# A change to a kernel

A Trainium2 kernel in raw Bass. Each change is traced through the code before it is run; then its result is given, and at the end why.

## The inputs

From the reference program:

~~~python
D_MODEL = 1024
BATCH = 1
SEQ = 512
DEPTH = 2
HEAD_DIM = 64
ROT_DIM = HEAD_DIM // 4
ROPE_THETA = 500000.0
A_HEADS = (D_MODEL // 2) // (2 * HEAD_DIM)
B_HEADS = (D_MODEL // 2) // HEAD_DIM
KV_LORA = D_MODEL // 4
IDX_HEADS = 4
IDX_DIM = 64
TOPK_MAX = 256
QBLOCK = 128
C_WIDTH = D_MODEL // 2
CONV_W = 3
POOL_WINDOWS = (2, 4, 8, 16)
POOL_WIDTH = D_MODEL // 2
POOL_GROUP = POOL_WIDTH // len(POOL_WINDOWS)
MEM_LEN = 256
X_HEADS = 4
X_HEAD_DIM = D_MODEL // 8
D_FF = 4 * D_MODEL
EPS = 1e-6
N_EVEN = (DEPTH + 1) // 2
N_ODD = DEPTH // 2
EVEN_SPLITS = (A_HEADS * 2 * HEAD_DIM, A_HEADS * 2 * HEAD_DIM, A_HEADS * 2 * HEAD_DIM,
               B_HEADS * HEAD_DIM, KV_LORA, IDX_HEADS * IDX_DIM, IDX_DIM, IDX_HEADS)
EVEN_IN = sum(EVEN_SPLITS)
ODD_SPLITS = (C_WIDTH, C_WIDTH, C_WIDTH, POOL_WIDTH)
ODD_IN = sum(ODD_SPLITS)
DEPTH_2 = 1
CHUNK = 64
D_MIX = D_MODEL
GROUP_W = D_MIX // 4
SB_HEADS = 4
SB_HEAD_DIM = GROUP_W // SB_HEADS
SB_BLOCK = 128
RG_BLOCKS = 4
def setup_inputs(seed=0):
    out = dict(first_inputs(seed))
    for name, value in second_inputs(seed + 1).items():
        if name != "x":
            out[name + "_2"] = value
    return out
def setup_inputs(seed=0):
    import zlib
    import numpy as np
    out = dict(_drawn_inputs(seed))
    spreads = {}
    factors = {'g_xattn': 4.033,
     'gq_x': 4.012,
     'gk_x': 3.884,
     'gq_b': 3.889,
     'gk_b': 3.334,
     'norm_ffn_g_2': 2.744}
    for name, (base, spread) in spreads.items():
        noise = np.random.default_rng([zlib.crc32(name.encode()), seed]).standard_normal(out[name].shape)
        drawn = base * np.exp(spread * noise) if base else spread * noise
        out[name] = __import__('jax').numpy.asarray(drawn.astype(out[name].dtype))
    for name, factor in factors.items():
        out[name] = (out[name] * factor).astype(out[name].dtype)
    return out
~~~

## The kernel

This version passes the check below. Parts that the changes do not touch are left out, as marked.

~~~python
from contextlib import ExitStack
import concourse.bass as bass
from concourse import mybir
ALU = mybir.AluOpType
ACT = mybir.ActivationFunctionType
AX = mybir.AxisListType.X
F32 = mybir.dt.float32
I32 = mybir.dt.int32
U32 = mybir.dt.uint32
F32R = mybir.dt.float32r
BF16 = mybir.dt.bfloat16
P = 128
D = 1024
S = 512
KT = D // P
# ... lines 16 to 24 left out
class Signal:
    def __init__(self, k, name):
        self.sem = k.ctx.enter_context(k.nc.semaphore(name))
        self.base = 0
    def at(self, n):
        return self.base + n
    def passed(self, n):
        self.base += n
class Chain:
    def __init__(self, k, name):
        self.sem = k.ctx.enter_context(k.nc.semaphore(name))
        self.count = 0
    def step(self, eng, ins):
        self.count += 1
        ins.then_inc(self.sem, 1)
        eng.wait_ge(self.sem, self.count)
# ... lines 41 to 43 left out
def cut(weight, row0, ktiles, col0, cols):
    rows = weight[row0:row0 + ktiles * P, col0:col0 + cols]
    return Unit(rows.rearrange("(k p) n -> p k n", p=P), ktiles, cols)
class Parts:
# ... lines 48 to 54 left out
    def round(self, act):
        return act.activation(self.high, self.whole, ACT.Copy)
    def rest(self, dve):
        return dve.tensor_tensor(self.low, self.whole, self.high.bitcast(F32), ALU.subtract)
def parts_of(k, whole, ctx):
    high, low = (k.sb(name, list(whole.shape), F32R, ctx=ctx) for name in ("high_parts", "low_parts"))
    every = tuple(slice(None) for _ in whole.shape)
    return Parts(whole[every], high[every], low[every])
def products_of(a, b):
    return [(a.high, b.high), (a.high, b.low), (a.low, b.high)]
class Core:
    def __init__(self, nc, ctx, ins, out):
        self.nc, self.ctx, self.ins, self.out = nc, ctx, ins, out
        self.tensors = 0
        self.x = self.sb("x_residual", [P, TT, D])
        self.hT = self.sb("hT", [P, KT, S])
# ... lines 71 to 75 left out
        self.psum = ctx.enter_context(nc.psum_tensor("psum", [P, 8, 512], F32))
        self.rows = nc.dram_tensor("expert_rows", [BLOCKS, P, D], F32, kind="Internal").ap()
        self.rows_cleared = ctx.enter_context(nc.semaphore("rows_cleared"))
        self.loaded = Signal(self, "weights_loaded")
        self.unit_rounded = Signal(self, "unit_rounded")
        self.unit_split = Signal(self, "unit_split")
        self.input_rounded = Signal(self, "input_rounded")
        self.input_split = Signal(self, "input_split")
        self.bank_full = Signal(self, "bank_full")
        self.bank_free = Signal(self, "bank_free")
        self.small_loaded = Signal(self, "small_loaded")
# ... lines 87 to 104 left out
        self.pe_made = Signal(self, "pe_made")
        self.dve_made = Signal(self, "dve_made")
        self.act_made = Signal(self, "act_made")
        self.pool_made = Signal(self, "pool_made")
# ... lines 109 to 115 left out
        self.units = weight_units(ins)
        self.consumed = 0
        self.used_at = {}
    def sb(self, name, shape, dtype=F32, ctx=None):
        self.tensors += 1
        return (ctx or self.ctx).enter_context(self.nc.sbuf_tensor(f"{name}_{self.tensors}", shape, dtype))
    def col(self, name, i, n=1):
        r, at = self.place[name]
        return self.cols[:, r, at + i:at + i + n]
    def block(self):
        return self.nc.Block(no_gpsimd_drain=True)
# ... lines 127 to 130 left out
    def unit(self, u):
# ... lines 132 to 135 left out
    def load_unit(self, sp, u):
        if u < len(self.units):
            if u >= 1:
                sp.wait_ge(self.unit_split.sem, u)
            sp.dma_start(self.unit(u).whole, self.units[u].source).then_inc(self.loaded.sem, 16)
    def round_unit(self, act, u):
        if u < len(self.units):
            act.wait_ge(self.loaded.sem, 16 * (u + 1))
            if u >= 2:
                act.wait_ge(self.bank_full.sem, self.used_at[u - 2])
            self.unit(u).round(act).then_inc(self.unit_rounded.sem, 1)
    def rest_of_unit(self, dve, u):
        if u < len(self.units):
            dve.wait_ge(self.unit_rounded.sem, u + 1)
            self.unit(u).rest(dve).then_inc(self.unit_split.sem, 1)
def weight_units(ins):
    units = []
    def columns(weight, widths, row0=0, ktiles=KT):
        at = 0
        for w in widths:
            units.append(cut(weight, row0, ktiles, at, w))
            at += w
    def cross(i):
        columns(ins["wq_x"][i], [512])
        columns(ins["wkv_x"][i], [512, 512])
        columns(ins["wo_x"][i], [1024], ktiles=4)
    def mlp(i):
        for part in range(MLP_PARTS + 1):
            if part < MLP_PARTS:
                units.append(cut(ins["w_up"][i], 0, KT, part * 512, 512))
            if part >= 1:
                units.append(cut(ins["w_down"][i], (part - 1) * 512, 4, 0, 1024))
    w = ins["w_in_e"][0]
    units.append(cut(w, 0, KT, INDEX, EVEN_WIDTH - INDEX))
    units.append(cut(w, 0, KT, LATENT, INDEX - LATENT))
    units.append(cut(w, 0, KT, 0, 512))
    units.append(cut(ins["w_kv_up_b"][0], 0, 2, 0, 1024))
    for at in (512, 1536, 1024):
        units.append(cut(w, 0, KT, at, 512))
# ... lines 175 to 181 stand in the diff
    columns(ins["w_in_2"][0], SECOND_UNITS)
    columns(ins["w_out_2"][0], [512, 512])
    return units
MLP_PARTS = 8
LATENT, INDEX, EVEN_WIDTH = 2048, 2304, 2628
SECOND_UNITS = [512, 256, 512, 512, 512, 256, 512, 260]
def project(k, jobs, evacuate, inputs=()):
    total = 0
    for job in jobs:
        total += len(job["banks"])
        k.used_at[job["unit"]] = k.bank_full.at(total)
    units = sorted({job["unit"] for job in jobs})
    first_job = {u: min(j for j, job in enumerate(jobs) if job["unit"] == u) for u in units}
    tiles = [x[:, c] for x in inputs for c in range(x.shape[1])]
    with k.block() as block:
        @block.sync
        def _(sp):
            for u in units:
                k.load_unit(sp, u + 2)
        @block.scalar
        def _(act):
            for tile in tiles:
                tile.round(act).then_inc(k.input_rounded.sem, 1)
            for u in units:
                k.round_unit(act, u + 1)
        @block.tensor
        def _(pe):
            n = 0
            split = 0
            for j, job in enumerate(jobs):
                pe.wait_ge(k.unit_split.sem, job["unit"] + 1)
                for b, (products, width) in enumerate(job["banks"]):
                    if n >= 8:
                        pe.wait_ge(k.bank_free.sem, k.bank_free.at(n - 7))
                    bank = k.psum[0:products[0][0].shape[-1], n % 8, 0:width]
                    for i, (lhsT, rhs) in enumerate(products):
                        needs = job.get("inputs_before", 0) + i + 1
                        if inputs and needs > split:
                            split = needs
                            pe.wait_ge(k.input_split.sem, k.input_split.at(split))
                        parts = products_of(lhsT, rhs)
                        for m, (a, c) in enumerate(parts):
                            ins = pe.matmul(bank, a, c, start=(i == 0 and m == 0),
                                            stop=(i == len(products) - 1 and m == len(parts) - 1))
                    ins.then_inc(k.bank_full.sem, 1)
                    n += 1
        @block.vector
        def _(dve):
            for i, tile in enumerate(tiles):
                dve.wait_ge(k.input_rounded.sem, k.input_rounded.at(i + 1))
                tile.rest(dve).then_inc(k.input_split.sem, 1)
            n = 0
            for j, job in enumerate(jobs):
                if first_job[job["unit"]] == j:
                    k.rest_of_unit(dve, job["unit"] + 1)
                for b, (products, width) in enumerate(job["banks"]):
                    dve.wait_ge(k.bank_full.sem, k.bank_full.at(n + 1))
                    bank = k.psum[0:products[0][0].shape[-1], n % 8, 0:width]
                    evacuate(dve, j, b, bank).then_inc(k.bank_free.sem, 1)
                    n += 1
    k.input_rounded.passed(len(tiles))
    k.input_split.passed(len(tiles))
    k.bank_full.passed(total)
    k.bank_free.passed(total)
    k.consumed = units[-1] + 1
def token_banks(k, u, hT, tiles=TT, col0=0, cols=None):
    w = k.unit(u)
# ... lines 249 to 252 left out
def feature_banks(k, u, hT, col0=0, cols=None):
    w = k.unit(u)
    cols = cols or w.shape[2]
    kt = w.shape[1]
    return [([(w[:, c, col0 + m:col0 + min(m + P, cols)], hT[:, c, :]) for c in range(kt)], hT.shape[2])
            for m in range(0, cols, P)]
# ... lines 259 to 281 left out
        def _(act):
            for j, (sources, dst, gain) in enumerate(jobs):
                if j % 2 == 1:
                    act.wait_ge(k.turned.sem, k.turned.at(j + 1))
                    bank = k.psum[0:dst.shape[0], j % 8, 0:dst.shape[1]]
                    act.activation(dst, bank, ACT.Copy, scale=1.0 if gain is None else gain)\
                       .then_inc(k.turned_odd.sem, 1)
# ... lines 289 to 291 left out
def row_norm(k, x, tiles, y, ctx):
    width = x.shape[2]
# ... lines 294 to 298 left out
        def _(act):
            for t in range(tiles):
                act.activation(y[:, t, :], x[:, t, :], ACT.Square, accum_out=ss[:, t:t + 1])\
                   .then_inc(k.squares.sem, 1)
            act.wait_ge(k.squares.sem, k.squares.at(tiles))
            act.activation(rms[:, :], ss[:, :], ACT.Sqrt, bias=k.eps[:, 0:1], scale=1.0 / width)\
               .then_inc(k.roots.sem, 1)
        @block.vector
        def _(dve):
            dve.wait_ge(k.roots.sem, k.roots.at(1))
            dve.reciprocal(rstd[:, :], rms[:, :]).then_inc(k.rstd.sem, 1)
            dve.wait_ge(k.rstd.sem, k.rstd.at(1))
            for t in range(tiles):
                dve.tensor_scalar(y[:, t, :], x[:, t, :], rstd[:, t:t + 1], None, ALU.mult)\
                   .then_inc(k.normalised.sem, 1)
# ... lines 314 to 317 left out
def norm_and_turn(k, x, tiles, gain, dst, y=None):
    with ExitStack() as ctx:
# ... lines 320 to 324 left out
        with k.block() as block:
            @block.scalar
            def _(act):
# ... lines 328 to 337 left out
                for c in range(1, KT, 2):
                    act.wait_ge(k.turned.sem, k.turned.at(c + 1))
                    act.activation(dst[:, c, 0:tiles * P], k.psum[:, c, 0:tiles * P], ACT.Copy,
                                   scale=gain[:, c:c + 1]).then_inc(k.turned_odd.sem, 1)
# ... lines 342 to 354 left out
            def _(pe):
                for t in range(tiles):
                    pe.wait_ge(k.normalised.sem, k.normalised.at(t + 1))
                    for c in range(KT):
                        ins = pe.transpose(k.psum[:, c, t * P:(t + 1) * P], y[:, t, c * P:(c + 1) * P],
                                           k.ident[:, :])
                        if t == tiles - 1:
                            ins.then_inc(k.turned.sem, 1)
# ... lines 363 to 372 left out
def project_out(k, mixT, ktiles=KT):
# ... lines 374 to 435 left out
    bank = k.psum[:, 6 + u % 2, first:first + out.shape[-1]]
# ... lines 437 to 440 left out
def attention(k, units, scale, neg_lambda=None, probs=None):
# ... lines 442 to 453 left out
            def _(pe):
                attention_products(k, pe, units, probs, attnT, comps)
# ... lines 456 to 505 left out
def dense_bank(k, pe, products, width, n, ring, split=False):
    if n >= ring:
        pe.wait_ge(k.bank_free.sem, k.bank_free.at(n - ring + 1))
    bank = k.psum[0:products[0][0].shape[-1], n % ring, 0:width]
    for i, (lhsT, rhs) in enumerate(products):
        if split:
            pe.wait_ge(k.input_split.sem, k.input_split.at(i + 1))
# ... lines 513 to 516 left out
    ins.then_inc(k.bank_full.sem, 1)
class TileNorm:
# ... lines 519 to 525 left out
    def square_and_root(self, act, t, added):
        k = self.k
        act.wait_ge(k.bank_free.sem, added)
# ... lines 529 to 535 left out
    def scale(self, dve, t):
# ... lines 537 to 567 left out
    def passed(self):
        k = self.k
        for signal in (k.squares, k.roots, k.rstd, k.normalised, k.turned_even, k.turned_odd):
            signal.passed(TT)
        k.turned.passed(2 * TT)
def out_and_norm(k, mixT, ktiles, gain, dst):
    BANKS = 6
    u = k.consumed
    with ExitStack() as ctx:
        mix = parts_of(k, mixT, ctx)
        norm = TileNorm(k, ctx, gain, dst)
        if ktiles == KT:
            banks = [(u + half, t, half, token_banks(k, u + half, mix)[t]) for half in range(2) for t in range(TT)]
        else:
            banks = [(u, t, half, token_banks(k, u, mix, col0=half * 512, cols=512)[t])
                     for t in range(TT) for half in range(2)]
        units = sorted({b[0] for b in banks})
        for unit in units:
            k.used_at[unit] = k.bank_full.at(max(n for n, b in enumerate(banks) if b[0] == unit) + 1)
        added = {t: k.bank_free.at(n + 1) for n, (_, t, half, _) in enumerate(banks) if half == 1}
        with k.block() as block:
            @block.sync
            def _(sp):
                for unit in units:
                    k.load_unit(sp, unit + 2)
            @block.tensor
            def _(pe):
                for n, (unit, t, half, (products, width)) in enumerate(banks):
                    pe.wait_ge(k.unit_split.sem, unit + 1)
                    dense_bank(k, pe, products, width, n, BANKS, n == 0)
                    if half == 1 and t >= 1:
                        norm.turn(pe, t - 1)
                norm.turn(pe, TT - 1)
            @block.scalar
            def _(act):
                for c in range(ktiles):
                    mix[:, c].round(act).then_inc(k.input_rounded.sem, 1)
# ... lines 605 to 612 left out
            def _(dve):
                for c in range(ktiles):
                    dve.wait_ge(k.input_rounded.sem, k.input_rounded.at(c + 1))
                    mix[:, c].rest(dve).then_inc(k.input_split.sem, 1)
                for n, (unit, t, half, (products, width)) in enumerate(banks):
                    if n == 0 or banks[n - 1][0] != unit:
                        k.rest_of_unit(dve, unit + 1)
                    dve.wait_ge(k.bank_full.sem, k.bank_full.at(n + 1))
                    x = k.x[:, t, half * 512:half * 512 + 512]
                    dve.tensor_tensor(x, k.psum[:, n % BANKS, 0:width], x, ALU.add).then_inc(k.bank_free.sem, 1)
# ... lines 623 to 632 left out
        k.consumed = units[-1] + 1
def mlp(k, i, gain, clear_rows=False):
    BANKS = 6
# ... lines 636 to 643 left out
        k.used_at[u] = k.bank_full.at(total)
    with ExitStack() as ctx:
# ... lines 646 to 659 left out
        with k.block() as block:
            @block.gpsimd
            def _(pool):
                if clear_rows:
                    pool.memset(zero[:, :, :], 0.0).then_inc(k.pool_made.sem, 1)
            @block.sync
            def _(sp):
                for u, _, _ in order:
                    k.load_unit(sp, u + 2)
                if clear_rows:
                    sp.wait_ge(k.rows_cleared, 16 * len(order))
            @block.tensor
            def _(pe):
                for u, is_up, j in order:
# ... lines 674 to 678 left out
                    banks = {(t, half): token_banks(k, u, hidden[j % 2], col0=half * 512, cols=512)[t]
# ... lines 680 to 758 left out
        k.consumed = order[-1][0] + 1
def heads_norm(k, groups):
    with ExitStack() as ctx:
# ... lines 762 to 771 left out
        with k.block() as block:
            @block.vector
            def _(dve):
# ... lines 775 to 778 left out
                for g, (x, out, gain) in enumerate(groups):
# ... lines 780 to 782 left out
                    scale = inv[:, spans[g]].rearrange("p (t h) -> p t h", t=t).unsqueeze(3)
# ... lines 784 to 790 left out
            def _(act):
# ... lines 792 to 795 left out
                for g, (x, out, gain) in enumerate(groups):
# ... lines 797 to 799 left out
                    act.activation(rms[:, spans[g]], ss[:, spans[g]], ACT.Sqrt, bias=k.eps[:, 0:1],
                                   scale=1.0 / x.shape[3]).then_inc(k.roots.sem, 1)
# ... lines 802 to 825 left out
    ins, nc = k.ins, k.nc
# ... lines 827 to 834 left out
        at = 0
# ... lines 836 to 869 left out
            def _(sp):
                k.load_unit(sp, 0)
                sp.wait_ge(k.pool_made.sem, k.pool_made.at(1))
                for dst, src in vectors[1::2]:
                    sp.dma_start(dst, src).then_inc(k.small_loaded.sem, 16)
                k.load_unit(sp, 1)
# ... lines 876 to 939 left out
        def _(dve):
            g_sub = k.col("g_sub_a", 0)
            k.dve.step(dve, dve.tensor_scalar(g_sub, g_sub, 1.0 - lam_init, None, ALU.mult))
# ... lines 943 to 949 left out
def cross(k, i):
    with ExitStack() as ctx:
# ... lines 952 to 956 left out
                def _(act):
                    act.dma_start(mem[:, :, :], k.ins["mem"][0].rearrange("(t p) d -> p t d", p=P))\
                       .then_inc(k.small_loaded.sem, 16)
            with k.block() as block:
                @block.scalar
                def _(act):
                    act.wait_ge(k.small_loaded.sem, k.small_loaded.at(16))
# ... lines 964 to 969 left out
        outs = [q, kk, v]
        projection = ctx.enter_context(ExitStack())
        tokens = parts_of(k, k.hT, projection)
        memory = parts_of(k, memT, projection)
        project(k, [{"unit": u, "banks": token_banks(k, u, tokens)},
                    {"unit": u + 1, "banks": token_banks(k, u + 1, memory, tiles=MEM // P), "inputs_before": KT},
                    {"unit": u + 2, "banks": token_banks(k, u + 2, memory, tiles=MEM // P), "inputs_before": KT}],
# ... lines 977 to 1005 left out
class EvenSignals:
    def __init__(self, k, ctx):
        def signal(what):
            return ctx.enter_context(k.nc.semaphore(f"even_{what}"))
# ... lines 1010 to 1027 left out
def even_projections(k, ctx, proj, kvb, unselected):
# ... lines 1029 to 1031 left out
    for unit, total in zip(range(u, u + 7), (4, 8, 12, 20, 24, 28, 32)):
        k.used_at[unit] = k.bank_full.at(total)
    E = EvenSignals(k, ctx)
    tokens = parts_of(k, k.hT, ctx)
# ... lines 1036 to 1059 left out
    with k.block() as block:
        @block.sync
        def _(sp):
            for unit in range(u, u + 7):
                k.load_unit(sp, unit + 2)
        @block.tensor
        def _(pe):
            def unit_banks(unit, n, tiles=range(TT), split=False):
                pe.wait_ge(k.unit_split.sem, unit + 1)
                banks = token_banks(k, unit, tokens)
# ... lines 1070 to 1099 left out
            pe.wait_ge(k.unit_split.sem, kv_u + 1)
            for half in range(2):
                banks = token_banks(k, kv_u, latent, col0=half * 512, cols=512)
# ... lines 1103 to 1111 left out
        def _(act):
            def evacuate(n, dst):
                act.wait_ge(k.bank_full.sem, k.bank_full.at(n + 1))
                act.activation(dst, bank(n, dst.shape[-1]), ACT.Copy).then_inc(k.bank_free.sem, 1)
            def square_heads(g):
                act.wait_ge(k.bank_free.sem, k.bank_free.at((12, 16, 24, 28)[g]))
# ... lines 1118 to 1122 left out
            def root_heads(g):
                act.wait_ge(E.summed, g + 1)
                act.activation(ss[:, g], ss[:, g], ACT.Sqrt, bias=k.eps[:, 0:1], scale=1.0 / 64).then_inc(E.rooted, 1)
# ... lines 1126 to 1131 left out
            for c in range(KT):
                tokens[:, c].round(act).then_inc(k.input_rounded.sem, 1)
            k.round_unit(act, ckv_u)
            for t in range(TT):
                act.wait_ge(k.bank_full.sem, k.bank_full.at(t + 1))
# ... lines 1137 to 1143 left out
            for t in range(TT):
                act.wait_ge(k.bank_full.sem, k.bank_full.at(4 + t + 1))
# ... lines 1146 to 1157 left out
            act.activation(kiT, k.psum[:, 5, :], ACT.Copy).then_inc(E.indexT_saved, 1)
# ... lines 1159 to 1195 left out
        def _(dve):
# ... lines 1197 to 1227 left out
            for c in range(KT):
                dve.wait_ge(k.input_rounded.sem, k.input_rounded.at(c + 1))
                tokens[:, c].rest(dve).then_inc(k.input_split.sem, 1)
# ... lines 1231 to 1237 left out
            dve.wait_ge(k.bank_free.sem, k.bank_free.at(TT))
# ... lines 1239 to 1247 left out
            dve.wait_ge(k.bank_free.sem, k.bank_free.at(2 * TT))
# ... lines 1249 to 1289 left out
        def _(pool):
            for g, (x, head_gain) in enumerate(heads):
                pool.wait_ge(E.inverse, g + 1)
                k.pool.step(pool, pool.tensor_tensor(x, x, ss[:, g].unsqueeze(3).broadcast_to([P, TT, 8, 64]), ALU.mult))
                k.pool.step(pool, pool.tensor_tensor(
                    x, x, head_gain.unsqueeze(1).unsqueeze(1).broadcast_to([P, TT, 8, 64]), ALU.mult))
                k.pool.step(pool, rope_one(k, pool, k.pool, x, pool_tmp))
# ... lines 1297 to 1300 left out
    k.consumed = va_u + 1
def even_mixer(k):
    norm_and_turn(k, k.x, TT, k.col("g_mix", 0, KT), k.hT)
    with ExitStack() as ctx:
# ... lines 1305 to 1313 left out
        inner = ctx.enter_context(ExitStack())
# ... lines 1315 to 1323 left out
        with k.block() as block:
            @block.sync
            def _(sp):
                sp.dma_start(k.x[:, :, :], k.ins["x"][0].rearrange("(t p) d -> p t d", p=P))\
                  .then_inc(k.small_loaded.sem, 16)
# ... lines 1329 to 1332 left out
    with k.block() as block:
        @block.vector
        def _(dve):
            dve.wait_ge(k.small_loaded.sem, k.small_loaded.at(16))
# ... lines 1337 to 1347 left out
def even_attention(k, a_tensors, b_tensors, unselected):
    AHEAD, TURNED, OUT = 3, 6, 7
    units = [PairUnit("a", g, t, a_tensors, unselected, k) for g in range(4) for t in range(TT)]
# ... lines 1351 to 1355 left out
    with ExitStack() as ctx:
# ... lines 1357 to 1361 left out
        scored, negmax, probs_ready, inverse, scaled, mixed, turned, copied, out_ready, out_saved = (
            ctx.enter_context(k.nc.semaphore(f"pair_{what}"))
# ... lines 1364 to 1379 left out
        with k.block() as block:
# ... lines 1381 to 1427 left out
            def _(act):
# ... lines 1429 to 1438 left out
                for u in range(n):
                    wait_to_copy(act, number[u, 0])
                    act.activation(copy_to(number[u, 0]), copy_from(number[u, 0]), ACT.Copy).then_inc(copied, 1)
                    if u + 2 < n:
                        exponents(u + 2)
                    if u >= 1 and units[u - 1].a:
                        act.wait_ge(out_ready, u)
                        act.activation(units[u - 1].out, out_bank(u - 1), ACT.Copy).then_inc(out_saved, 1)
            @block.gpsimd
            def _(pool):
                for u in range(n):
                    if units[u].a:
                        pool.wait_ge(inverse, u + 1)
                        second = probs[:, u % AHEAD, 1, 0:units[u].keys]
                        pool.tensor_scalar(second, second, inv[:, u % 8, 1:2], k.neg_lambda[:, 0:1], ALU.mult, ALU.mult)\
                            .then_inc(scaled, 1)
            @block.vector
            def _(dve):
# ... lines 1457 to 1471 left out
                    pair = lambda a: a.rearrange("p (c w) -> p c w", c=2)
                    dve.tensor_tensor(pair(units[u].out), pair(out_bank(u)),
                                      inv[:, u % 8, :].unsqueeze(2).broadcast_to([P, 2, 64]), ALU.mult)\
                       .then_inc(out_saved, 1)
                for u in range(AHEAD):
                    maxima(u)
                invert(0)
                invert(1)
                mix(0)
                for u in range(n):
                    if u + 1 < n and units[u + 1].a:
                        mix(u + 1)
                    if u + AHEAD < n:
                        maxima(u + AHEAD)
                    if u + 2 < n:
                        invert(u + 2)
                    if not units[u].a:
                        i = number[u, 1]
                        wait_to_copy(dve, i)
                        dve.tensor_copy(copy_to(i), copy_from(i)).then_inc(copied, 1)
                    if u >= 1 and not units[u - 1].a:
# ... lines 1493 to 1540 stand in the diff
                        back = 2 ** r
                        k.dve.step(dve, dve.tensor_tensor(dst[:, PAD:], src[:, PAD:], src[:, PAD - back:PAD - back + S],
# ... lines 1543 to 1567 stand in the diff
    n = len(units)
    with ExitStack() as ctx:
        probs = k.sb("sb_probs", [P, 2, 1, 512], ctx=ctx)
        attnT = k.sb("sb_attnT", [P, 2, 4, P], ctx=ctx)
        soft = k.sb("sb_soft", [P, 2, 512], ctx=ctx)
        pos = k.sb("sb_pos", [P, 512], ctx=ctx)
        run = k.sb("sb_run", [P, 2, 1 + 512], ctx=ctx)
        log_a = k.sb("sb_log_a", [P, 2, 512], ctx=ctx)
        neg_total = k.sb("sb_neg_total", [P, 2, 1], ctx=ctx)
        with k.block() as block:
            @block.tensor
            def _(pe):
                attention_products(k, pe, units, probs, attnT, 1)
            @block.scalar
            def _(act):
                def softs(u):
                    w = units[u]["keys"]
                    s = soft[:, u % 2, 0:w]
                    act.wait_ge(k.scores_ready.sem, k.scores_ready.at(u + 1))
                    if u >= 2:
                        act.wait_ge(k.negmax_ready.sem, k.negmax_ready.at(u - 1))
                    k.act.step(act, act.activation(s, score_bank(k, units, u, 0), ACT.Abs, scale=scale))
                    k.act.step(act, act.activation(s, s, ACT.Exp, scale=-1.0))
# ... lines 1591 to 1603 left out
            def _(dve):
                k.dve.step(dve, dve.memset(run[:, :, 0:1], 0.0))
                def logs(u):
# ... lines 1607 to 1612 left out
                    k.dve.step(dve, dve.tensor_scalar(pos[:, 0:w], z, scale, 0.0, ALU.mult, ALU.max))
                    k.dve.step(dve, dve.tensor_tensor_scan(r[:, 1:1 + w], pos[:, 0:w], soft[:, u % 2, 0:w], 0.0,
                                                           ALU.add, ALU.add))
                    k.dve.step(dve, dve.scalar_tensor_tensor(out=log_a[:, u % 2, 0:w], in0=z, scalar=scale,
# ... lines 1617 to 1631 left out
def conv4(k, dve, x, c, weight, bias, tiles, out):
    first = PAD - 3
    k.dve.step(dve, dve.tensor_scalar(out, x[:, c, first:first + S], k.col(weight, c), k.col(bias, c),
                                      ALU.mult, ALU.add))
    for tap in (1, 2, 3):
        at = first + tap
        k.dve.step(dve, dve.scalar_tensor_tensor(out=out, in0=x[:, c, at:at + S], scalar=k.col(weight, tiles * tap + c),
                                                 in1=out, op0=ALU.mult, op1=ALU.add))
# ... lines 1640 to 1649 left out
def feature_norm(k, o, ones, width, gain, dst, sq, rms, factor=None):
    both = width == 2 * P
    with k.block() as block:
# ... lines 1653 to 1664 left out
        def _(pe):
            pe.wait_ge(k.dve_made.sem, k.dve_made.at(1))
            for c in range(2):
# ... lines 1668 to 1672 left out
                ins.then_inc(k.pe_made.sem, 1)
        @block.scalar
        def _(act):
            for c in range(2):
                act.wait_ge(k.pe_made.sem, k.pe_made.at(c + 1))
                act.activation(rms[:, c, :], k.psum[:, c, :], ACT.Sqrt, bias=k.eps[:, 0:1], scale=1.0 / width)\
                   .then_inc(k.act_made.sem, 1)
# ... lines 1680 to 1682 left out
def rg_lru(k, x, gate, dst):
    with ExitStack() as ctx:
# ... lines 1685 to 1690 left out
        mult = k.sb("rg_mult", [P, 2, S], ctx=ctx)
# ... lines 1692 to 1694 left out
        with k.block() as block:
            @block.gpsimd
            def _(pool):
                pool.memset(wbd[:], 0.0).then_inc(k.pool_made.sem, 1)
            @block.sync
            def _(sp):
                sp.wait_ge(k.pool_made.sem, k.pool_made.at(1))
                for i, name in enumerate(("rg_wa_2", "rg_wx_2")):
                    for c in range(2):
                        for n in range(2):
                            at = slice(64 * n, 64 * n + 64)
                            sp.dma_start(wbd[at, i, c, at], k.ins[name][0, 2 * c + n]).then_inc(k.small_loaded.sem, 16)
# ... lines 1707 to 1735 left out
            def _(pe):
                pe.wait_ge(k.dve_made.sem, k.dve_made.at(1))
                pe.wait_ge(k.small_loaded.sem, k.small_loaded.at(16 * 8))
                for i in range(2):
                    for c in range(2):
                        ins = pe.matmul(k.psum[:, 2 * i + c, :], wbd[:, i, c, :], xc[:, c, :], start=True, stop=True)
                ins.then_inc(k.pe_made.sem, 1)
            @block.scalar
            def _(act):
                act.wait_ge(k.dve_made.sem, k.dve_made.at(1))
                k.act.step(act, act.activation(tiny[:, 1, :], tiny[:, 0, :], ACT.Abs))
                act.activation(tiny[:, 1, :], tiny[:, 1, :], ACT.Exp, scale=-1.0).then_inc(k.act_made.sem, 1)
                act.wait_ge(k.pe_made.sem, k.pe_made.at(1))
# ... lines 1749 to 1769 left out
def hgrn2(k, q, f, v, g, dst, scratch):
# ... lines 1771 to 1788 left out
    with ExitStack() as ctx:
# ... lines 1790 to 1818 left out
        with k.block() as block:
# ... lines 1820 to 1845 left out
            def _(dve):
                x = k.col("hg_lower_bounds_2", 0, 2)
                dve.tensor_tensor(lb[:, 0, :], x, x, ALU.subtract).then_inc(k.dve_made.sem, 1)
# ... lines 1849 to 1978 left out
            def _(act):
# ... lines 1980 to 1984 left out
                for half in range(2):
                    act.wait_ge(turned.sem, turned.at(half + 1))
                    act.activation(vT[:, 2 * half:2 * half + 2, :], k.psum[:, 6 + half, :].rearrange("p (t e) -> p t e", t=2),
                                   ACT.Copy).then_inc(turned_saved.sem, 1)
# ... lines 1989 to 1999 left out
                for half in range(2):
                    act.wait_ge(turned.sem, turned.at(2 + half + 1))
                    act.activation(keyT[:, 2 * half:2 * half + 2, :], k.psum[:, 2 + half, :].rearrange("p (t e) -> p t e", t=2),
                                   ACT.Copy).then_inc(turned_saved.sem, 1)
# ... lines 2004 to 2007 left out
                for c in range(2):
                    act.activation(dst[:, c, :], k.psum[:, c, :], ACT.Copy).then_inc(o_saved.sem, 1)
        k.dve_made.passed(1)
        feature_norm(k, dst, pair[:, :], 64, "hg_norm_g_2", dst, inner_f[:, :, 0:S], prefix, factor=g[:, :, :])
def mamba2(k, z, xbc, dt, out, w_all):
    with ExitStack() as ctx:
# ... lines 2014 to 2023 left out
        with k.block() as block:
            @block.gpsimd
            def _(pool):
                k.pool.step(pool, pool.memset(later[:, :], 0.0))
                k.pool.step(pool, pool.affine_select(out=later[:, :], in_=later[:, :], compare_op=ALU.is_ge,
                                                     fill=MASKED, base=0, pattern=[[1, P]], channel_multiplier=-1))
            @block.sync
            def _(sp):
                sp.dma_start(skip[:, :], k.ins["m2_d_2"][0].partition_broadcast(P)).then_inc(k.small_loaded.sem, 16)
                sp.dma_start(small[:, 0:1], k.ins["m2_dt_bias_2"][0].unsqueeze(1)).then_inc(k.small_loaded.sem, 16)
                sp.dma_start(small[:, 1:2], k.ins["m2_a_log_2"][0].unsqueeze(1)).then_inc(k.small_loaded.sem, 16)
                sp.wait_ge(k.small_loaded.sem, k.small_loaded.at(48))
# ... lines 2036 to 2055 left out
            def _(act):
                act.wait_ge(k.dve_made.sem, k.dve_made.at(7))
                k.act.step(act, act.activation(e, dt, ACT.Abs))
                act.activation(small[:, 2:3], small[:, 1:2], ACT.Exp)
                act.activation(e, e, ACT.Exp, scale=-1.0).then_inc(k.act_made.sem, 1)
                for c in range(6):
                    act.activation(sig[:, c, :], sig[:, c, :], ACT.Sigmoid).then_inc(k.act_made.sem, 1)
# ... lines 2063 to 2137 left out
            def _(act):
                act.activation(sig[:, 0:2, :].rearrange("p a (b e) -> p (a b) e", b=2), z, ACT.Sigmoid)\
                   .then_inc(k.act_made.sem, 1)
                for i, (h, s) in enumerate(steps):
                    act.wait_ge(k.scores_ready.sem, k.scores_ready.at(i + 1))
                    a = arg[:, i % 2, 0:S - s * P]
                    act.activation(a, a, ACT.Exp).then_inc(k.probs_ready.sem, 1)
# ... lines 2145 to 2151 left out
def second_mixer(k, probe=None):
    with ExitStack() as ctx:
# ... lines 2154 to 2160 left out
        inner = ctx.enter_context(ExitStack())
# ... lines 2162 to 2165 left out
            def _(pool):
                pool.memset(rg_x[:, :, 0:PAD], 0.0)
                k.pool.step(pool, pool.memset(xbc[:, :, 0:PAD], 0.0))
        u = k.consumed
        projection = inner.enter_context(ExitStack())
        tokens = parts_of(k, k.hT, projection)
        banks = [feature_banks(k, u, tokens), token_banks(k, u + 1, tokens), feature_banks(k, u + 2, tokens),
# ... lines 2173 to 2182 left out
        mixT = k.hT
# ... lines 2184 to 2212 left out
class Experts:
    def __init__(self, k, name, tables, one_by_one):
        def signal(what):
            return k.ctx.enter_context(k.nc.semaphore(f"{name}_{what}"))
# ... lines 2217 to 2258 left out
        bank = k.psum[:, 2 + n % 2, :].rearrange("p (f two) -> p f two", two=2)
# ... lines 2260 to 2324 left out
    def up_half(self, pe, j, wait_unit, xg, par):
        k, T = self.k, self.tables
        for pair in range(2):
            w = [wait_unit(pe, 2 * pair), wait_unit(pe, 2 * pair + 1)]
            banks = [k.psum[64 * g:64 * g + 64, 2 + pair, :] for g in range(2)]
# ... lines 2330 to 2359 left out
        bank = k.psum[:, 2 + pair, :].rearrange("p (f two) -> p f two", two=2)
# ... lines 2361 to 2449 left out
            def _(sp):
                for n in range(RING):
                    sp.dma_start(ring_view(k, n), expert_unit(k, 0, n)).then_inc(base.loaded[n], 16)
# ... lines 2453 to 2473 left out
                def _(pool):
                    extras.count_off(pool)
# ... lines 2476 to 2505 left out
        step = lambda ins: k.dve.step(dve, ins)
# ... lines 2507 to 2535 left out
        step = lambda ins: k.dve.step(dve, ins)
# ... lines 2537 to 2544 left out
        step = lambda ins: k.dve.step(dve, ins)
# ... lines 2546 to 2575 left out
            def step(i, b, j, first, last):
                if last and b == PER_ROUND - 1:
                    return
                for n in range(PER_EXPERT):
                    E.unit_used(sp, j, n)
                    sp.dma_start(ring_view(k, n), expert_unit(k, PER_ROUND * i + b + 1, n)).then_inc(E.loaded[n], 16)
# ... lines 2582 to 2753 left out
        before = k.sb("before", [P, P], ctx=ctx)
# ... lines 2755 to 2769 left out
            def _(sp):
                sp.dma_start(wr[:, :, :], k.ins["router_w_2"][0].rearrange("(k p) e -> p k e", p=P))\
                  .then_inc(k.small_loaded.sem, 16)
                sp.dma_start(br[:, :], k.ins["router_b_2"][0].partition_broadcast(P)).then_inc(k.small_loaded.sem, 16)
                sp.dma_start(bd[:, :], k.ins["moe_b_down_2"][0]).then_inc(k.small_loaded.sem, 16)
                sp.wait_ge(k.pool_made.sem, k.pool_made.at(1))
                for r in rows:
                    sp.dma_start(bias[r, :], k.ins["moe_b_gu_2"][0]).then_inc(k.bias_loaded.sem, 16)
# ... lines 2778 to 2893 left out
def combine_and_finish(k, T, base):
    with ExitStack() as ctx:
# ... lines 2896 to 2905 left out
        with k.block() as block:
            @block.gpsimd
            def _(pool):
                pool.wait_ge(base.stored, 16 * EXPERTS)
                for t in range(TT):
                    for n in range(4):
                        pool.indirect_dma_start(row(t, n), None, every_row,
                                                bass.IndirectOffsetOnAxis(ap=T.row[:, t, n:n + 1], axis=0))\
                            .then_inc(fetched[t], 16)
            @block.vector
            def _(dve):
                def scale(t):
# ... lines 2918 to 2968 left out
    arrays, ins = {}, {}
# ... lines 2970 to 2972 left out
        ins[name] = nc.dram_tensor(f"in_{name}", a.shape, mybir.dt.from_np(a.dtype), kind="ExternalInput").ap()
# ... lines 2974 to 2977 left out
~~~

## The check

Each version is built for the chip and then run in the instruction-level simulator with its race detector on. The run must end, and the outputs must be finite and agree with the reference within bounds. A version can fail by a data race, a semaphore race, a deadlock, NaN or inf, wrong values, a read of memory that it has not written, or a refusal by the build. The simulator fills memory that was never written with NaN and refuses most reads of bytes that still belong to an earlier tile.

## Change 1, to the kernel above

~~~diff
--- before.py
+++ after.py
@@ -175,7 +175,8 @@
     columns(ins["w_out_e"][0], [512, 512])
     cross(0)
     mlp(0)
-    columns(ins["w_in_o"][0], [512] * 4)
+    for part in (3, 1, 2, 0):
+        units.append(cut(ins["w_in_o"][0], 0, KT, part * 512, 512))
     columns(ins["w_out_o"][0], [512, 512])
     cross(1)
     mlp(1)
@@ -1493,48 +1494,67 @@
                         save(u - 1)
                 save(n - 1)
 def odd_mixer(k):
-    PAD = 16
+    PAD, BANKS, POOLED = 16, 6, 6
+    u = k.consumed
     with ExitStack() as ctx:
-        gb = k.sb("odd_gb", [P, 4, S], ctx=ctx)
-        gc = k.sb("odd_gc", [P, 4, S], ctx=ctx)
+        conv = k.sb("odd_conv", [P, 4, S], ctx=ctx)
         hc = k.sb("odd_hc", [P, 4, PAD + S], ctx=ctx)
         zd = k.sb("odd_zd", [P, 4, PAD + S], ctx=ctx)
         sums = k.sb("odd_sums", [P, 2, PAD + S], ctx=ctx)
-        acc = k.sb("odd_acc", [P, S], ctx=ctx)
+        short = k.sb("odd_short_windows", [P, 4, PAD], ctx=ctx)
         wp = k.sb("odd_w_pool", [P, 4, P], ctx=ctx)
+        tokens = parts_of(k, k.hT, ctx)
+        mixT = k.hT
+        pooled_ready, product_ready, product_saved = (
+            ctx.enter_context(k.nc.semaphore(f"odd_{what}")) for what in ("pooled_ready", "product_ready", "product_saved"))
+        for j in range(4):
+            k.used_at[u + j] = k.bank_full.at(4 * j + 4)
         with k.block() as block:
             @block.gpsimd
             def _(pool):
                 pool.memset(sums[:, :, 0:PAD], 0.0)
                 pool.memset(hc[:, :, 0:PAD], 0.0)
                 k.pool.step(pool, pool.memset(zd[:, :, 0:PAD], 0.0))
+                for g in range(4):
+                    window = 2 ** (g + 1)
+                    for t in range(window - 1):
+                        ins = pool.memset(short[:, g, t:t + 1], window / (t + 1))
+                ins.then_inc(k.pool_made.sem, 1)
             @block.sync
             def _(sp):
                 sp.dma_start(wp[:, :, :], k.ins["w_pool"][0].rearrange("g c d -> c g d"))\
                   .then_inc(k.small_loaded.sem, 16)
-                sp.wait_ge(k.small_loaded.sem, k.small_loaded.at(16))
-        k.small_loaded.passed(16)
-        u = k.consumed
-        outs = [gb[:, :, :], gc[:, :, :], hc[:, :, PAD:], zd[:, :, PAD:]]
-        with ExitStack() as inner:
-            tokens = parts_of(k, k.hT, inner)
-            project(k, [{"unit": u + j, "banks": feature_banks(k, u + j, tokens)} for j in range(4)],
-                    lambda dve, j, b, bank: dve.tensor_copy(outs[j][:, b, :], bank), [tokens])
-        mixT = k.hT
-        with k.block() as block:
+                for j in range(4):
+                    k.load_unit(sp, u + j + 2)
+            @block.tensor
+            def _(pe):
+                for j in range(4):
+                    pe.wait_ge(k.unit_split.sem, u + j + 1)
+                    for b, (products, width) in enumerate(feature_banks(k, u + j, tokens)):
+                        dense_bank(k, pe, products, width, 4 * j + b, BANKS, j == 0 and b == 0)
+                        if j == 1:
+                            if b == 0:
+                                pe.wait_ge(k.small_loaded.sem, k.small_loaded.at(16))
+                            pe.wait_ge(pooled_ready, b + 1)
+                            if b >= 2:
+                                pe.wait_ge(product_saved, b - 1)
+                            pe.matmul(k.psum[:, POOLED + b % 2, :], wp[:, b, :], zd[:, b, PAD:], start=True, stop=True)\
+                              .then_inc(product_ready, 1)
+            @block.scalar
+            def _(act):
+                for c in range(KT):
+                    tokens[:, c].round(act).then_inc(k.input_rounded.sem, 1)
+                k.round_unit(act, u + 1)
+                k.round_unit(act, u + 2)
+                for g in range(4):
+                    act.wait_ge(product_ready, g + 1)
+                    act.activation(mixT[:, 4 + g, :], k.psum[:, POOLED + g % 2, :], ACT.Copy,
+                                   scale=k.col("pool_scale", g)).then_inc(product_saved, 1)
+                k.round_unit(act, u + 3)
+                k.round_unit(act, u + 4)
             @block.vector
             def _(dve):
-                k.dve.step(dve, dve.tensor_tensor(hc[:, :, PAD:], hc[:, :, PAD:], gc[:, :, :], ALU.mult))
-                for g in range(4):
-                    k.dve.step(dve, dve.tensor_scalar(acc[:, :], hc[:, g, PAD - 2:PAD - 2 + S],
-                                                      k.col("conv_w", g), None, ALU.mult))
-                    for tap in (1, 2):
-                        at = PAD - 2 + tap
-                        k.dve.step(dve, dve.scalar_tensor_tensor(out=acc[:, :], in0=hc[:, g, at:at + S],
-                                                                 scalar=k.col("conv_w", 4 * tap + g), in1=acc[:, :],
-                                                                 op0=ALU.mult, op1=ALU.add))
-                    k.dve.step(dve, dve.tensor_tensor(mixT[:, g, :], acc[:, :], gb[:, g, :], ALU.mult))
-                for g in range(4):
+                def pool_windows(g):
                     src = zd[:, g, :]
                     for r in range(g + 1):
                         dst = sums[:, r % 2, :]
@@ -1543,25 +1563,49 @@
                                                           ALU.add))
                         src = dst
                     window = 2 ** (g + 1)
-                    for t in range(window - 1):
-                        k.dve.step(dve, dve.tensor_scalar(src[:, PAD + t:PAD + t + 1], src[:, PAD + t:PAD + t + 1],
-                                                          window / (t + 1), None, ALU.mult))
-                    dve.scalar_tensor_tensor(out=gb[:, g, :], in0=src[:, PAD:], scalar=1.0 / window,
-                                             in1=zd[:, g, PAD:], op0=ALU.mult, op1=ALU.subtract)\
-                       .then_inc(k.dve_made.sem, 1)
-                    dve.wait_ge(k.dve_made.sem, k.dve_made.at(g + 1))
-                for g in range(4):
-                    dve.wait_ge(k.pe_made.sem, k.pe_made.at(g + 1))
-                    k.dve.step(dve, dve.tensor_scalar(mixT[:, 4 + g, :], k.psum[:, g, :], k.col("pool_scale", g),
-                                                      None, ALU.mult))
-            @block.tensor
-            def _(pe):
-                for g in range(4):
-                    pe.wait_ge(k.dve_made.sem, k.dve_made.at(g + 1))
-                    pe.matmul(k.psum[:, g, :], wp[:, g, :], gb[:, g, :], start=True, stop=True)\
-                      .then_inc(k.pe_made.sem, 1)
-        k.dve_made.passed(4)
-        k.pe_made.passed(4)
+                    few = src[:, PAD:PAD + window - 1]
+                    k.dve.step(dve, dve.tensor_tensor(few, few, short[:, g, 0:window - 1], ALU.mult))
+                    dve.scalar_tensor_tensor(out=zd[:, g, PAD:], in0=src[:, PAD:], scalar=1.0 / window,
+                                             in1=zd[:, g, PAD:], op0=ALU.mult, op1=ALU.subtract).then_inc(pooled_ready, 1)
+                    dve.wait_ge(pooled_ready, g + 1)
+                def convolve(g):
+                    k.dve.step(dve, dve.tensor_scalar(conv[:, g, :], hc[:, g, PAD - 2:PAD - 2 + S], k.col("conv_w", g), None,
+                                                      ALU.mult))
+                    for tap in (1, 2):
+                        at = PAD - 2 + tap
+                        k.dve.step(dve, dve.scalar_tensor_tensor(out=conv[:, g, :], in0=hc[:, g, at:at + S],
+                                                                 scalar=k.col("conv_w", 4 * tap + g), in1=conv[:, g, :],
+                                                                 op0=ALU.mult, op1=ALU.add))
+                for c in range(KT):
+                    dve.wait_ge(k.input_rounded.sem, k.input_rounded.at(c + 1))
+                    tokens[:, c].rest(dve).then_inc(k.input_split.sem, 1)
+                dve.wait_ge(k.pool_made.sem, k.pool_made.at(1))
+                for j in range(4):
+                    k.rest_of_unit(dve, u + j + 1)
+                    for b in range(4):
+                        n = 4 * j + b
+                        bank = k.psum[:, n % BANKS, :]
+                        dve.wait_ge(k.bank_full.sem, k.bank_full.at(n + 1))
+                        if j == 0:
+                            dve.tensor_copy(zd[:, b, PAD:], bank).then_inc(k.bank_free.sem, 1)
+                            dve.wait_ge(k.bank_free.sem, k.bank_free.at(n + 1))
+                            pool_windows(b)
+                        elif j == 1:
+                            dve.tensor_copy(conv[:, b, :], bank).then_inc(k.bank_free.sem, 1)
+                        elif j == 2:
+                            dve.wait_ge(k.bank_free.sem, k.bank_free.at(n - 3))
+                            dve.tensor_tensor(hc[:, b, PAD:], bank, conv[:, b, :], ALU.mult).then_inc(k.bank_free.sem, 1)
+                            dve.wait_ge(k.bank_free.sem, k.bank_free.at(n + 1))
+                            convolve(b)
+                        else:
+                            dve.tensor_tensor(mixT[:, b, :], bank, conv[:, b, :], ALU.mult).then_inc(k.bank_free.sem, 1)
+        k.pool_made.passed(1)
+        k.small_loaded.passed(16)
+        k.input_rounded.passed(KT)
+        k.input_split.passed(KT)
+        k.bank_full.passed(16)
+        k.bank_free.passed(16)
+        k.consumed = u + 4
     out_and_norm(k, k.hT, KT, k.col("g_xattn", KT, KT), k.hT)
 PAD = 4
 def stick_breaking(k, units, scale):
~~~

### Trace

1. Hunks in order.
 - `weight_units`: the four w_in_o units keep their shape (KT by 512) but are queued as column parts 3, 1, 2, 0.
 - Buffers: `gb`, `gc`, `acc` go; `conv`, `short` come; `tokens` is opened in `ctx`; three raw semaphores are added; `k.used_at` is set by hand.
 - Pool: 26 memsets into `short`, then `pool_made`.
 - Sync: the wp load, then `load_unit(u+2..u+5)`.
 - PE: 16 dense banks over PSUM banks 0-5, plus four products in banks 6-7.
 - ACT: rounds, and evacuation of products into `mixT[:, 4+g]`.
 - DVE: pool windows, convolution and gating inside the evacuation loop.
 - Tail: `passed` counts and `k.consumed`.

2. Does the part order match its use? Before, outs were gb, gc, hc, zd for parts 0, 1, 2, 3. Now j=0 writes `zd` (part 3), j=1 puts part 1 into `conv`, j=2 forms part 2 times `conv` into `hc`, and j=3 multiplies part 0 by the convolution. The mapping and both products are as before.

3. Space per partition: removed are 8192+8192+2048 bytes; added are 8192+256. `tokens` (32 KiB) already lived beside the old tensors during `project`. The peak shrinks.

4. Pool. Does `pool_made` cover all memsets? Window-1 is 1, 3, 7, 15, so columns 0..14 at most of PAD=16 are written, and `short[:, g, 0:window - 1]` reads exactly those. The increment sits on the last memset only. The Trainium skill says each Q7 core takes its share in order and an instruction completes when all eight cores are done, so completion of the last implies all earlier ones. DVE executes `dve.wait_ge(k.pool_made.sem, k.pool_made.at(1))` before it touches `sums`, `hc`, `zd` or `short`. Nothing on Pool reads another core's partitions. Closed.

5. Weight ring. `load_unit(X)` needs unit_split ≥ X; round of X needs loaded 16(X+1) and used_at[X-2]; rest of X needs unit_rounded ≥ X+1.
 - On entry u is split and u+1 is loaded by the earlier phase's `unit + 2`.
 - ACT rounds u+1; DVE rests it at j=0; sync loads u+2; ACT rounds u+2 once bank_full reaches at(4), after the PE's j=0 banks.
 - DVE at j=1 rests u+2; sync loads u+3; ACT rounds it after four products and at(8).
 - DVE at j=2 rests u+3; sync loads u+4; ACT rounds at at(12).
 - DVE at j=3 rests u+4; sync loads u+5.
 The state on exit equals what `project` left: u+4 split, u+5 loading. used_at values 4, 8, 12, 16 count dense banks only; product matmuls increment `product_ready`, so these counts hold.

6. Is there a cycle among PE, ACT and DVE? PE j=0 writes n=0..3 without ring waits. DVE j=0 needs bank_full 1..4 and its own chains only, so pooled_ready reaches 4 whatever PE does at j=1.
 - PE j=1, b=0: n=4, waits wp and pooled_ready 1, product in bank 6.
 - b=1: n=5, pooled_ready 2, bank 7.
 - b=2: n=6 waits bank_free at(1), then pooled_ready 3 and product_saved 1.
 - b=3: n=7 waits at(2), pooled_ready 4, product_saved 2.
 ACT reaches its product loop after round u+2, which needs only bank_full at(4) and the load released by DVE's first rest. DVE j=1 needs unit_rounded u+3, given before the product loop. DVE j=2 waits for round u+3, behind product 4, which needs pooled_ready 4 (done) and bank_free at(2) (done). Before DVE j=3, PE's n=11 needs at(6), freed at j=1, so at(12) is reached. No cycle.

7. PSUM reuse. Dense n waits at(n-5): n=6 waits at(1), the release of bank 0; n=15 (bank 3) waits at(10), the release of n=9, also bank 3. Product b=2 rewrites bank 6 only after ACT's first read incremented product_saved; b=3 waits 2 for bank 7. The rings are disjoint, and inside each ring the waits order PE and the engine that reads the bank, so no bank is touched by two engines at once.

8. Is hT overwritten while still an input? The matmuls use `high` and `low` only, per `products_of`. hT itself is read by the rounds and by DVE's `rest`. PE's first bank passes split true and waits `input_split.at(i + 1)` up to 8. ACT writes `mixT[:, 4+g]` after product_ready, which follows that wait on PE. DVE writes `mixT[:, b]` at j=3 after bank_full at(13), behind the same wait. Both are ordered after every read of hT.

9. DVE data on its own queue; the Trainium skill warns that a same-engine read after write needs a semaphore.
 - j=0: copy to `zd`, wait at(n+1), then windows. Each partial sum is stepped, the short-window multiply is stepped, and the final op is followed by `dve.wait_ge(pooled_ready, g + 1)`, so `sums` may be reused by b+1.
 - `back` reaches 8, so reads start at column 8 or later, inside the zero pad. The factor window/(t+1) times 1/window gives 1/(t+1), as before.
 - The last op reads and writes the same `zd` range, element for element.
 - j=2, n=8: waits at(5), the release of n=4, the copy to `conv[:, 0]`; n=11 waits at(8) for n=7. `hc` is then waited on by at(n+1) before `convolve`, whose writes are stepped.
 - j=3 reads `conv` already stepped.
 `hc` taps start at PAD-2, zeroed by Pool.

10. PE product: `zd[:, b, PAD:]` is 512 contiguous fp32 of SBUF, moving 512, stationary `wp[:, b, :]` 128 wide, output one bank. PE waits pooled_ready b+1, and no later write goes to `zd[:, b, PAD:]`. For wp, PE waits small_loaded at(16), the full increment of the single DMA, before its first product. Closed.

11. Operand rules: `tensor_tensor` at j=2 and j=3 has one PSUM input and one SBUF input. ACT takes a [P, 1] `scale` on Copy, legal as a per-partition operand. No Pool instruction touches PSUM.

12. Counts at the tail: pool_made 1, small_loaded 16, input_rounded and input_split 8 each, bank_full and bank_free 16 each. All match the increments. The raw semaphores start in this phase and are not reused later in it. The body of `dense_bank` partly stands in omitted lines; the printed part fixes its waits and its increment. Whether a released semaphore number is reset is not printed either.

13. Weighing: no fault was found. The riskiest new access is ACT's write of `mixT[:, 4+g]` over hT inside the projection block, closed by `pe.wait_ge(k.input_split.sem, k.input_split.at(i + 1))` ahead of every product. Next is the coupling of ACT's product waits with the weight ring, closed because the products need nothing from DVE past its j=0 pass. The forecast is a pass.

Verdict before the run: it passes the check (chance of passing: 90 in 100).

### Result

The version passed the check. It also gave the right result on a Trainium2 chip.

## Why change 1 passed

A near version failed with a data race:

~~~text
RaceCondition: Single-core race (core 0)
READ(odd_conv_101) without proper synchronization with prior op WRITE(odd_conv_101) which is DVE instruction #720, but this READ is only synchronized with DVE instructions through #719.
Prior Instruction I-7767 : DVE TensorCopy wait:S[bank_full]>=157 out=[dt.float32@odd_conv_101_set:[[2048, 128], [1, 512]]] in=[dt.float32@psum_set+2048:[[4096, 128], [1, 512]]]  update:S[bank_free]++1
[cut]
~~~

From that version to this one:

~~~diff
--- before.py
+++ after.py
@@ -1594,4 +1594,5 @@
                             dve.tensor_copy(conv[:, b, :], bank).then_inc(k.bank_free.sem, 1)
                         elif j == 2:
+                            dve.wait_ge(k.bank_free.sem, k.bank_free.at(n - 3))
                             dve.tensor_tensor(hc[:, b, PAD:], bank, conv[:, b, :], ALU.mult).then_inc(k.bank_free.sem, 1)
                             dve.wait_ge(k.bank_free.sem, k.bank_free.at(n + 1))
~~~

The easiest place to break is the buffer `conv`, used as a relay inside one DVE queue. At j=1, `dve.tensor_copy(conv[:, b, :], bank)` writes it, and no wait on its own increment follows at j=1. At j=2 the multiply into `hc[:, b, PAD:]` reads it.

The near version lacked only `dve.wait_ge(k.bank_free.sem, k.bank_free.at(n - 3))`, and its message names a READ of `odd_conv_101` against a DVE TensorCopy. The `psum_set+2048` in that copy, counted in elements of a 512-wide bank, is bank 4, so the write is n=4. The reader is likely n=8, b=0.

With the line, n=8 waits for at(5), the increment of copy n=4; n=11 waits for at(8), that of n=7. The bank_free increments of this phase are all on DVE, so the count names the copy.

The rule comes from the message, and the Trainium skill's VectorE page agrees that program order on DVE does not make a read after a write safe. That page also says one intervening DVE op removed the stale read; three copies and the `rest` of unit u+3 stand between n=4 and n=8, so whether the near version would go wrong on a chip is not run.

`zd` has its own wait at at(n+1) before `pool_windows(b)`, and `hc` has one before `convolve(b)`.

The trace in hindsight. Step 9 decided it: it placed the at(n-3) wait between the `conv` copy and its reader, and its counts at(5) and at(8) recount correctly. Step 13 ranked the write over hT as riskiest, while the near run shows the `conv` read as a place that does fail without its wait.

Step 6 is false where it says DVE j=0 "needs bank_full 1..4 and its own chains only": it also waits for `input_rounded` up to at(8), `pool_made` at(1), and `unit_rounded` u+2 through `k.rest_of_unit(dve, u + j + 1)`. Its conclusion of no cycle still stands, since ACT and Pool give these before ACT's product loop.

Step 12 left open the omitted lines of `dense_bank` and whether a released semaphore number is reset; the pass settles the omitted lines for the simulator, and the right result on the chip showed no fault from either there.

To carry over. When evacuation is split so that one DVE pass stores a factor and a later DVE pass multiplies by it, check for a wait that covers the storing instruction, such as one on its own increment, or an explicit drain, before the read, and recount a wait's value for the first and last trip.
